# A change to a kernel

A Trainium2 kernel in raw Bass. Each change is traced through the code before it is run; then its result is given, and at the end why.

## The inputs

From the reference program:

~~~python
D_MODEL = 1024
BATCH = 1
SEQ = 256
DEPTH = 1
HGRN_EXPAND = 128
HGRN_WIDTH = D_MODEL
HGRN_HEADS = HGRN_WIDTH // HGRN_EXPAND
HGRN_HEAD_V = HGRN_WIDTH // HGRN_HEADS
HGRN_CHUNK = 16
POOL_WINDOWS = (2, 4, 8, 16)
POOL_GROUPS = len(POOL_WINDOWS)
POOL_WIDTH = D_MODEL
POOL_GROUP_DIM = POOL_WIDTH // POOL_GROUPS
D_FF = 4 * D_MODEL
IN_COLS = 4 * HGRN_WIDTH + POOL_WIDTH + 2 * D_MODEL
DEEPNORM_ALPHA = (2.0 * DEPTH) ** 0.25
DEEPNORM_BETA = (8.0 * DEPTH) ** -0.25
LN_EPS = 1e-5
RMS_EPS = 1e-6
N_MEM = 256
EPS = 1e-6
NEG = -1e30
ROPE_THETA = 10000.0
MOBA_HEADS = 8
MOBA_HD = 64
MOBA_WIDTH = MOBA_HEADS * MOBA_HD
MOBA_BLOCK = 256
MOBA_TOPK = 3
Q_CHUNK = 128
GMLP_GROUPS = 8
GMLP_GD = 64
GMLP_WIDTH = GMLP_GROUPS * GMLP_GD
GMLP_CHUNK = 128
N_BRANCH = 2
IN_COLS_2 = 3 * MOBA_WIDTH + 2 * GMLP_WIDTH + N_BRANCH * D_MODEL
XA_HEADS = 4
XA_HD = 128
XA_WIDTH = XA_HEADS * XA_HD
PEER_HEADS = 8
PEER_NKEYS = 128
PEER_N = PEER_NKEYS * PEER_NKEYS
PEER_DQ = 256
def setup_inputs(seed=0):
    out = dict(first_inputs(seed))
    for name, value in second_inputs(seed + 1).items():
        if name != "x":
            out[name + "_2"] = value
    return out
def setup_inputs(seed=0):
    import zlib
    import numpy as np
    out = dict(_drawn_inputs(seed))
    spreads = {}
    factors = {'lb_logits': 3.216,
     'hgrn_norm_g': 3.805,
     'norm_mix_g_2': 4.353,
     'gmlp_norm_g_2': 6.915,
     'norm_xa_g_2': 8.0,
     'norm_mem_g_2': 8.0,
     'norm_ffn_g_2': 27.84,
     'final_g_2': 31.91}
    for name, (base, spread) in spreads.items():
        noise = np.random.default_rng([zlib.crc32(name.encode()), seed]).standard_normal(out[name].shape)
        drawn = base * np.exp(spread * noise) if base else spread * noise
        out[name] = __import__('jax').numpy.asarray(drawn.astype(out[name].dtype))
    for name, factor in factors.items():
        out[name] = (out[name] * factor).astype(out[name].dtype)
    return out
~~~

## The kernel

This version passes the check below. Parts that the changes do not touch are left out, as marked.

~~~python
from contextlib import ExitStack
import numpy as np
import concourse.bass as bass
import concourse.mybir as mybir
P = 128
T = 256
MT = T // P
D = 1024
DC = D // P
HEADS = 8
CH = 16
NCH = T // CH
# ... lines 13 to 35 left out
BLOCK, RING, GROUPS = {}, {}, {}
_b = _r = 0
for _n, _nb, _ng in STAGES:
    BLOCK[_n], RING[_n], GROUPS[_n] = _b, _r, (_nb, _ng)
# ... lines 40 to 46 left out
def half_end(b, h=1):
    return 2 * b + h + 1
# ... lines 49 to 55 left out
for _n, _p in [("x", 2), ("pooled", 4), ("o", 4), ("m", 4), ("mem", 4), ("ln1", 4), ("h", 16),
# ... lines 57 to 61 left out
for _n, _k in [("kT", 4), ("sc", 4), ("sx", 4), ("U", 2 * NPAIR - 2), ("osum", 1), ("obc", 4), ("memT", 4), ("ln1T", 4),
# ... lines 63 to 80 left out
        self.eng, self.sem, self.n, self.dyn = eng, sem, 0, 0
# ... lines 82 to 111 left out
def build(nc, weights, vecs, consts, xT, x, mem, rows, gws, gbs, subkeys, experts, out):
    ctx = ExitStack()
    with ctx:
# ... lines 115 to 124 left out
        def unit(name, u, shape, dt=F32, off=0):
            size = int(np.prod(shape[1:])) * 4
            o = BASE + SMALL + u * UB + off
            assert o + size <= BASE + SMALL + 24 * UB
            return nc.alloc_sbuf_tensor_at(name, shape, dt, offset=o)
        def sem(name):
            return ctx.enter_context(nc.semaphore(name))
        con = small("con", [P, NCON])
        vec = small("vec", [P, NVEC])
        def C(n):
            o, k = CON[n]
            return con[:, o:o + k]
        ident, ones = C("ident"), C("ones")
        raw = [unit(f"raw{s}", s, [P, DC, 256]) for s in range(4)]
        w_lo = [unit(f"w_lo{s}", s, [P, DC, 256], F32R) for s in range(4)]
        w_hi = [unit(f"w_hi{s}", 4 + s, [P, DC, 256], F32R) for s in range(4)]
        def pair(name, u, chunks, u2=None, off2=0):
# ... lines 142 to 147 stand in the diff
        KE = unit("KE", 16, [P, HEADS, T])
        G = unit("G", 17, [P, HEADS, T])
        EG = unit("EG", 18, [P, HEADS, T])
        KI = unit("KI", 19, [P, HEADS, T])
        VN = unit("VN", 10, [P, MT, HEADS, P])
        KE2 = unit("KE2", 18, [P, HEADS, T])
        KN = unit("KN", 17, [P, MT, HEADS, P])
# ... lines 155 to 158 left out
        PV = unit("PV", 23, [P, DC, T])
        sumA = unit("sumA", 12, [P, DC, T + 16])
        sumB = unit("sumB", 12, [P, 6, T + 16], off=8 * (T + 16) * 4)
        GA = unit("GA", 19, [P, DC, T])
        GB = unit("GB", 16, [P, DC, T])
        SQ = unit("SQ", 20, [P, HEADS, MT, P])
        DG = unit("DG", 17, [P, HEADS * MT, P])
        MB = unit("MB", 14, [P, DC, T])
        AM = unit("AM", 18, [P, 4, 2, T])
        MEM = unit("MEM", 21, [P, MT, D])
        XR = unit("XR", 23, [P, MT, D])
        LNR = unit("LNR", 22, [P, 2, D])
        HT = pair("HT", 14, FF // P, 18)
# ... lines 172 to 177 stand in the diff
        GA2 = unit("GA2", 14, [P, DC, T])
        GB2 = unit("GB2", 15, [P, DC, T])
        QR = unit("QR", 16, [P, 2, 2, T])
        KR = unit("KR", 16, [P, 2, 2, T], off=4096)
        V2 = unit("V2", 17, [P, MT, 512])
        GU = unit("GU", 17, [P, 4, T], off=4096)
        GV = unit("GV", 18, [P, MT, 512])
        WS = unit("WS", 18, [P, 8, P], off=4096)
        R1 = unit("R1", 9, [P, 2, T])
        R2 = unit("R2", 9, [P, 2, T], off=2048)
        AS = unit("AS", 19, [P, 4, 384])
        ATT = unit("ATT", 20, [P, 4, 384])
        AT = pair("AT", 22, 4, 22, 4096)
        GM = pair("GM", 16, 4, 16, 4096)
        GR = unit("GR", 20, [P, 512], off=6144)
        BS = unit("BS", 19, [P, 4, P], off=6144)
        ZB = unit("ZB", 21, [P, 2, 2, MT, P])
        MA = unit("MA", 9, [P, DC, T])
# ... lines 196 to 199 left out
        AXo = pair("AXo", 12, 4, 12, 4096)
        H4 = unit("H4", 10, [P, DC, T])
        PQW = {j: unit(f"PQW{j}", u, [P, DC, 256])
               for j, u in ((2, 14), (3, 15), (4, 7), (5, 4), (6, 9), (7, 13))}
        QP = unit("QP", 20, [P, 2, T], off=6144)
# ... lines 205 to 207 left out
        XO_END = half_end(PQ0 - 1)
# ... lines 209 to 212 left out
        for n, u, j in ((10, 3, 0), (19, 0, 1), (35, 14, 2), (52, 15, 3), (69, 7, 4), (86, 4, 5), (99, 9, 6),
                        (103, 13, 7), (104, 10, 7)):
            OPENED[n] = (u, half_end(PQ0 + j))
# ... lines 216 to 226 left out
        eq0 = unit("eq0", 17, [P, 2, 16, 16], off=4096)
# ... lines 228 to 250 left out
        eq = unit("eq", 20, [P, 2, 16, 16], off=4096)
# ... lines 252 to 260 left out
        psum = ctx.enter_context(nc.psum_tensor("ps", [P, 8, 512], F32))
        def bank(r):
            return psum[:, r % 2, :]
        def aux(a):
            return psum[:, 2 + a % 2, :]
        TURNED = ("ln1T", "h2T")
        def norm_turn(m, q):
            return ("h3Ta", q) if m == 0 else (("h3Tb", "h3Tc")[q], 0)
# ... lines 269 to 275 stand in the diff
        def wait_query(eng, j, m):
            if m:
                eng.wait_ge(gemm_done, half_end(PQ0 + j))
            else:
                eng.wait_ge(half_done, 5 + j)
            return bank(RING["pq"] + QUERIES.index((j, m)))[:, 0:T]
        raw_ready = [sem(f"raw_ready{s}") for s in range(4)]
        hi_ready, lo_ready = sem("hi_ready"), sem("lo_ready")
        split_hi, split_lo = sem("split_hi"), sem("split_lo")
        first_in, gemm_done = sem("first_in"), sem("gemm_done")
        drained = [sem(f"drained{s}") for s in range(2)]
# ... lines 287 to 297 left out
        intra_done, o_done, sq_done, o_var, o_std = (
            sem("intra_done"), sem("o_done"), sem("sq_done"), sem("o_var"), sem("o_std"))
        diag_ready, o_ready, pooled_ready, m_ready = (
            sem("diag_ready"), sem("o_ready"), sem("pooled_ready"), sem("m_ready"))
        mem_sq, mem_ms, mem_sd, mem_z = sem("mem_sq"), sem("mem_ms"), sem("mem_sd"), sem("mem_z")
        ln_var, ln_std, ln_z, ln_op = sem("ln_var"), sem("ln_std"), sem("ln_z"), sem("ln_op")
        x_res = sem("x_res")
# ... lines 305 to 310 stand in the diff
            sem("gv_sq"), sem("gv_ms"), sem("gv_sd"), sem("gv_n"), sem("ws_masked"), sem("gm_ready"))
        m2_ready = sem("m2_ready")
        half_done, xn_sq, xn_ms, xn_sd, xn_r, xn_gain, xt_second = (
            sem("half_done"), sem("xn_sq"), sem("xn_ms"), sem("xn_sd"), sem("xn_r"), sem("xn_gain"),
            sem("xt_second"))
        top_v, top_e, idx_ready = sem("top_v"), sem("top_e"), sem("idx_ready")
        row_in = {u: sem(f"row_in{u}") for u in R}
# ... lines 318 to 323 left out
        def group(eng, stage, j):
            eng.wait_ge(gemm_done, group_end(stage, j))
            return bank(RING[stage] + j)
        def drain(ins, stage, j):
            ins.then_inc(drained[(RING[stage] + j) % 2], 1)
        def wait_drained(eng, stage, j):
            r = RING[stage] + j
            eng.wait_ge(drained[r % 2], r // 2 + 2)
        def wide(eng, stage, n):
            eng.wait_ge(gemm_done, half_end(BLOCK[stage] + WBLOCKS[stage] * (n // 2 + 1) - 1))
            return psum[:, 4 + n, :]
# ... lines 335 to 341 left out
        def has_lo(eng, name, j):
            eng.wait_ge(split_lo, SPLIT[name] + j + 1)
# ... lines 344 to 360 left out
        def v3(ap, n):
            return ap.rearrange("p (a b) -> p a b", a=n)
        block = ctx.enter_context(nc.Block())
        @block.sync
        def _(sp):
            def load_x(h):
                sp.dma_start(XF[:, 4 * h:4 * h + 4, :], xT[:, 4 * h:4 * h + 4, :]).then_inc(x_in[h], 16)
            def load(b, s, after=None):
                if after is not None:
                    sp.wait_ge(gemm_done, after)
# ... lines 371 to 375 left out
            half = DC // 2 * 256
# ... lines 377 to 386 left out
            with sp.Fori(0, BLOCK["xq"] // 4) as i:
                for s in range(4):
                    load(i * 4 + (4 + s), s, i * 8 + half_end(s))
# ... lines 390 to 392 left out
            load(BLOCK["xq"] + 1, (BLOCK["xq"] + 1) % 4, half_end(BLOCK["wo2"] + 1))
# ... lines 394 to 411 left out
        def _(pe):
            def take(s, ready):
                pe.wait_ge(lo_ready, ready)
                return w_hi[s], w_lo[s]
            def free_bank(r):
                pe.wait_ge(drained[r % 2], r // 2 + 1)
            def parts(w, op):
                return ((w[0], op[1]), (w[1], op[0]), (w[0], op[0]))
            def across(dst, w, op, ks, first=True, last=True, k0=0):
                for c in range(2):
                    for i in ks:
                        for n, (a, b) in enumerate(parts(w, op)):
                            mm = pe.matmul(dst[:, c * T:(c + 1) * T], a[:, i, c * P:(c + 1) * P],
# ... lines 425 to 427 left out
                                           skip_group_check=True)
                return mm
            def down(dst, w, op, ks, first=True, last=True, k0=0):
                for m in range(MT):
                    for i in ks:
                        for n, (a, b) in enumerate(parts(w, op)):
                            mm = pe.matmul(dst[:, m * 256:(m + 1) * 256],
# ... lines 435 to 437 left out
                                           skip_group_check=True)
                return mm
            def halves_of(kind, dst, s, op, ready, need=None, first=True, last=True, k0=0, mid=None):
                for h in range(2):
                    if mid and h == 1:
                        mid()
                    w = take(s, ready + h)
                    if need:
                        has_lo(pe, *need[h])
                    kind(dst, w, op, range(4 * h, 4 * h + 4), first and h == 0, last and h == 1, k0
                         ).then_inc(gemm_done, 1)
            def one(stage, j, op, kind, need=None, mid=None):
                r, b = RING[stage] + j, BLOCK[stage] + j
                free_bank(r)
                halves_of(kind, bank(r), b % 4, op, half_end(b, 0), need, mid=mid)
            def query(j, m, hs=(0, 1)):
# ... lines 454 to 456 left out
                for h in hs:
# ... lines 458 to 467 left out
                    if m:
                        mm.then_inc(gemm_done, 1)
# ... lines 470 to 481 left out
            def wide_groups(stage, op, name=None, mid=None):
                for g in range(2):
                    if mid and g == 1:
                        mid()
                    for k in range(WBLOCKS[stage]):
                        b = BLOCK[stage] + WBLOCKS[stage] * g + k
                        for h in range(2):
# ... lines 489 to 491 left out
                            for m in range(MT):
                                for i in (2 * h, 2 * h + 1):
                                    for n, (a, o) in enumerate(parts(w, op)):
                                        mm = pe.matmul(
# ... lines 496 to 499 left out
                                            skip_group_check=True)
                            mm.then_inc(gemm_done, 1)
            def first_of(name):
                return ((name, 1), (name, 3))
            def halves(stage, j, op, kind, need=None):
                b = BLOCK[stage] + j
                for h in range(2):
# ... lines 507 to 511 left out
                    kind(bank(r), w, op, range(4 * h, 4 * h + 4), k0=-4 * h).then_inc(gemm_done, 1)
# ... lines 513 to 555 left out
            def intra(q):
# ... lines 557 to 559 left out
                for h in range(4 * q, 4 * q + 4):
                    dst = psum[:, 4 + h // 2, (h % 2) * T:(h % 2 + 1) * T]
                    for m in range(MT):
                        mm = pe.matmul(dst[:, m * P:(m + 1) * P], VN[:, m, h, :], PT[:, m, h, :],
                                       start=(h % 2 == 0 and m == 0), stop=True,
                                       skip_group_check=True)
                mm.then_inc(intra_done, 1)
            def before(c):
# ... lines 568 to 571 left out
                for h in range(HEADS):
                    t0 = (h % 2) * T + c * PAIR
                    mm = pe.matmul(psum[:, 4 + h // 2, t0:t0 + PAIR], S[:, c % 2, h, :],
                                   Q[:, h, c * PAIR:(c + 1) * PAIR], start=False, stop=True,
                                   skip_group_check=True)
# ... lines 577 to 586 left out
            one("pv", 0, opA, across)
            ke_turn(0)
            ke_turn(1)
            one("pv", 1, opA, across)
            ke_turn(2)
            ke_turn(3)
            one("pv", 2, opA, across)
            scores(0)
            scores(1)
            one("pv", 3, opA, across)
            scores(2)
            scores(3)
            one("og", 0, opA, across)
            cross(0)
            cross(1)
            one("og", 1, opA, across)
            cross(2)
            cross(3)
            one("og", 2, opA, across)
# ... lines 606 to 608 left out
            for n in range(1, NPAIR):
                st, j = [("og", 3), ("ga", 0), ("ga", 1), ("ga", 2), ("ga", 3), ("gb", 0),
                         ("gb", 1)][n - 1]
                one(st, j, opA, across, mid=lambda: before(n))
                if n < NPAIR - 1:
                    adds(n)
            one("gb", 2, opA, across)
# ... lines 616 to 623 left out
            one("gb", 3, opA, across, mid=lambda: head_sums(1).then_inc(aux_done, 1))
            def pool_groups(h):
                b = BLOCK["pool"]
                w = take(b % 4, half_end(b, h))
                for g in (2 * h, 2 * h + 1):
                    has_lo(pe, "pooled", g)
                    r = RING["pool"] + g
                    free_bank(r)
                    mm = across(bank(r), w, opB, range(2 * g, 2 * g + 2))
                mm.then_inc(gemm_done, 1)
# ... lines 634 to 644 left out
            one("wa", 0, opC, across, first_of("o"))
            for j in range(1, 4):
                one("wa", j, opC, across)
# ... lines 648 to 650 left out
            def memory_rest():
                to_across("memT", MEM, 2)
                to_across("memT", MEM, 3)
            wide_groups("wo", opA, "m", memory_rest)
            has_lo(pe, "mem", 3)
            one("xka", 0, opB, across)
            pe.wait_ge(ln_z, 1)
# ... lines 658 to 671 stand in the diff
            def turn_mixed():
                pe.wait_ge(rms_z, 2)
                for j in range(4):
                    to_across("h2T", XN, j)
            one("xkb", 0, opB, across, mid=turn_mixed)
            one("q2", 0, opC, across, first_of("h2"))
            one("q2", 1, opC, across)
            for j in range(2):
                one("k2", j, opC, across)
            for j in range(2):
                one("v2", j, opC, down)
            def att_scores(a):
# ... lines 684 to 687 left out
                for part in range(2):
                    for h in range(4):
                        rw = slice(32 * h, 32 * h + 32)
                        dst = psum[:, 4 + h, :]
                        mm = pe.matmul(dst[:, 0:P], QR[rw, a, part, 0:P], KR[rw, a, part, 0:P],
                                       start=(part == 0), stop=(part == 1), skip_group_check=True)
                        mm = pe.matmul(dst[:, P:3 * P], QR[rw, a, part, P:T], KR[rw, a, part, :],
                                       start=False, stop=(part == 1), skip_group_check=True)
                mm.then_inc(quad_done, 1)
            def att_turn(a):
                pe.wait_ge(att_p, a + 1)
                for h in range(4):
                    for n in range(3):
                        mm = pe.transpose(psum[:, 4 + h, n * P:(n + 1) * P],
                                          AS[:, h, n * P:(n + 1) * P], ident)
                mm.then_inc(quad_done, 1)
            def att_values(a):
# ... lines 705 to 708 left out
                for h in range(4):
# ... lines 710 to 712 left out
                    pe.matmul(o, V2[:, 0, vs], ATT[:, h, 0:T], start=True, stop=False,
                              skip_group_check=True)
                    mm = pe.matmul(o[:, P:T], V2[:, 1, vs], ATT[:, h, T:3 * P], start=False,
                                   stop=True, skip_group_check=True)
                mm.then_inc(aux_done, 1)
            def spatial(n):
                dst = free_aux("z", n)
                for c in range(2):
                    for m in range(MT):
                        for half in range(2):
                            g = 2 * (2 * n + c) + half
                            mm = pe.matmul(dst[64 * half:64 * half + 64,
                                               (c * MT + m) * P:(c * MT + m + 1) * P],
                                           GV[:, m, g * 64:(g + 1) * 64], WS[:, g, :],
                                           start=True, stop=True, skip_group_check=True)
                mm.then_inc(aux_done, 1)
            att_scores(0)
            for j in range(2):
                one("gu", j, opC, across)
            att_turn(0)
            one("gv", 0, opC, down)
            att_scores(1)
            one("gv", 1, opC, down)
            att_values(0)
            one("ga2", 0, opC, across)
            one("ga2", 1, opC, across)
            att_turn(1)
            one("ga2", 2, opC, across)
            att_values(1)
            one("ga2", 3, opC, across)
            one("gb2", 0, opC, across)
            one("gb2", 1, opC, across)
# ... lines 745 to 748 left out
            one("gb2", 2, opC, across)
            one("gb2", 3, opC, across)
            for j in range(2):
                halves("ma", j, AT, across, "at")
            for j in range(2):
                halves("gm", j, GM, across, "gm")
            def side_half(stage, op, g, m, k, h):
# ... lines 756 to 758 left out
                for i in (2 * h, 2 * h + 1):
                    for n, (a, o) in enumerate(parts(w, op)):
                        mm = pe.matmul(psum[:, 4 + 2 * m + g, :], o[:, 4 * k + i, m * P:(m + 1) * P],
# ... lines 762 to 764 left out
                                       skip_group_check=True)
                if m:
                    mm.then_inc(gemm_done, 1)
# ... lines 768 to 773 left out
            def both_sides(stage, op, name):
                nk = WBLOCKS[stage]
                for k in range(nk):
                    b = BLOCK[stage] + k
                    for h in range(2):
                        w = take(b % 4, half_end(b, h))
                        has_lo(pe, name, 2 * k + h)
                        for m in range(MT):
                            for i in (2 * h, 2 * h + 1):
                                for n, (a, o) in enumerate(parts(w, op)):
                                    mm = pe.matmul(psum[:, 4 + 2 * m, :], o[:, 4 * k + i, m * P:(m + 1) * P],
# ... lines 785 to 787 left out
                                                   skip_group_check=True)
                        mm.then_inc(gemm_done, 1)
# ... lines 790 to 796 left out
            def cross_query(m, pieces):
                r = RING["xq"] + m
                for k, h in pieces:
# ... lines 800 to 810 left out
                    if m:
                        mm.then_inc(gemm_done, 1)
# ... lines 813 to 889 left out
            def sums(it, g):
                m = it // 8
                pe.wait_ge(dg_ready, 8 * it + g + 1)
                for k in range(*PICKS[it][g]):
                    rows_ = wait_row(pe, it, k)
                    for n in range(2):
                        mm = pe.matmul(psum[:, 4 + 2 * m + n, :], DIAG[:, k, :],
                                       rows_[:, D + n * 512:D + (n + 1) * 512],
                                       start=(it % 8 == 0 and k == 0), stop=True,
                                       skip_group_check=True)
# ... lines 900 to 932 left out
        def _(act):
            st = Steps(act, act_step)
            def upper(s, in_at, first=False, halves_=(0, 1)):
                for h in halves_:
                    if h or not first:
                        act.wait_ge(raw_ready[s], in_at)
                    else:
                        act.wait_ge(first_in, 16)
                    act.activation(w_hi[s][:, 4 * h:4 * h + 4, :], raw[s][:, 4 * h:4 * h + 4, :],
                                   ACT.Copy).then_inc(hi_ready, 1)
# ... lines 943 to 950 left out
            def evac(stage, j, dst, func, further=True):
                pb = group(act, stage, j)
                drain(act.activation(dst, v3(pb, 2), func), stage, j)
                if further:
                    ahead(BLOCK[stage] + j + 3)
            def hi_of(j, src, op):
                act.activation(two(op, j)[0], src, ACT.Copy).then_inc(split_hi, 1)
            def hi_turned(name, j, op, gain=None):
                pa = batch(act, name, j)
                if gain is None:
                    return act.activation(two(op, j)[0], v3(pa, 2), ACT.Copy).then_inc(split_hi, 1)
                for c in (2 * j, 2 * j + 1):
                    g = vec[:, VEC[gain] + c:VEC[gain] + c + 1]
                    src = pa[:, (c % 2) * T:(c % 2 + 1) * T]
                    ins = act.activation(op[0][:, c, :], src, ACT.Copy, scale=g)
# ... lines 966 to 986 left out
            for j in range(4):
                evac("pv", j, PV[:, 2 * j:2 * j + 2, :], ACT.Copy)
                for n in (2 * j, 2 * j + 1) if j < 2 else ():
                    pa = batch(act, "kT", n)
                    drain_aux(act.activation(KN[:, n // 2, 4 * (n % 2):4 * (n % 2) + 4, :], v3(pa, 4),
                                             ACT.Copy), "kT", n)
            def after_chunks():
                act.wait_ge(o_done, 1)
                act.activation(SQ[:, :, :, :].rearrange("p h m t -> p (h m t)"),
                               psum[:, 4:8, :].rearrange("p a b -> p (a b)"), ACT.Square
                               ).then_inc(sq_done, 1)
                act.dma_start(MEM[:, :, :], mem.rearrange("(m p) d -> p m d", p=P)).then_inc(mem_in, 16)
                for g in range(4):
                    act.wait_ge(pooled_ready, g + 1)
                    hi_of(g, PV[:, 2 * g:2 * g + 2, :], opB)
            for st_, dst in (("og", OG), ("ga", GA), ("gb", GB)):
# ... lines 1003 to 1005 left out
                for j in range(4):
# ... lines 1007 to 1009 left out
                    if (st_, j) == ("gb", 2):
                        act.wait_ge(o_var, 1)
                        act.activation(st16[:, :], st16[:, :], ACT.Sqrt).then_inc(o_std, 1)
                        has_lo(act, "pooled", 3)
# ... lines 1014 to 1020 left out
            for j in range(4):
                act.wait_ge(o_ready, j + 1)
                hi_of(j, OG[:, 2 * j:2 * j + 2, :], opC)
            ahead(31)
            st.sync()
            act.activation(mrs[:, :], msq[:, :], ACT.Copy).then_inc(mem_sq, 1)
# ... lines 1027 to 1029 left out
            for j in range(4):
                ahead(31 + j)
                act.wait_ge(m_ready, j + 1)
                hi_of(j, AM[:, j], opA)
            for j in range(4):
                hi_turned("memT", j, opB, "memg")
# ... lines 1036 to 1039 left out
            ahead(BLOCK["wo"] + 6)
            evac("xka", 0, KX[:, 0:2, :], ACT.Copy, further=False)
            for j in range(4):
                act.wait_ge(ln_op, j + 1)
                hi_of(j, LT[:, j % 2], opC)
                if j == 1:
                    ahead(BLOCK["up"] + 2)
            r0, b0 = RING["up"], BLOCK["up"]
# ... lines 1048 to 1061 stand in the diff
            act.dma_start(LNR[:, :, :], rows[2:4, :].partition_broadcast(P)).then_inc(rows_in, 16)
            ahead(BLOCK["xkb"])
            act.wait_ge(ln_var, 2)
            act.activation(rst[:, :], rst[:, :], ACT.Sqrt).then_inc(ln_std, 1)
            def warm(func):
                st.then(act.activation(lbd[:, 2:3], C("zero"), func))
            def root(n):
                act.wait_ge(rms_ms, n)
                act.activation(rst[:, :], rst[:, :], ACT.Sqrt).then_inc(rms_sd, 1)
            def scaled(n):
                act.wait_ge(rms_rst, n)
                act.activation(XN[:, 1, :], XR[:, 1, :], ACT.Copy, scale=rst[:, 1:2]).then_inc(rms_z, 1)
            act.wait_ge(gemm_done, half_end(BLOCK["down"] + 15))
# ... lines 1075 to 1088 left out
            for j in range(2):
                evac("xv", j, VX[:, :, 256 * j:256 * j + 256], ACT.Copy, further=False)
            for j in range(4):
                hi_turned("h2T", j, opC, "mixg")
                if j == 1:
                    ahead(BLOCK["q2"] + 1)
            evac("xkb", 0, KX[:, 2:4, :], ACT.Copy, further=False)
            ahead(BLOCK["q2"] + 2)
            ahead(BLOCK["v2"] + 1)
            for j in range(2):
                evac("v2", j, V2[:, :, 256 * j:256 * j + 256], ACT.Copy)
# ... lines 1100 to 1110 left out
            def turned(a, n, src, dst):
                act.wait_ge(quad_done, n)
                act.activation(dst, src, ACT.Copy).then_inc(att_t, 1)
# ... lines 1114 to 1117 left out
            turned(0, 2, psum[:, 4:8, 0:384], ATT[:, :, :])
# ... lines 1119 to 1133 left out
            turned(1, 4, psum[:, 4:8, 0:384], ATT[:, :, :])
            for j in range(2, 4):
                evac("ga2", j, GA2[:, 2 * j:2 * j + 2, :], ACT.Sigmoid)
            hi_of(1, v3(batch(act, "pv1"), 2), AT)
# ... lines 1138 to 1144 left out
            for j in range(4):
                act.wait_ge(m2_ready, j + 1)
                hi_of(j, AM[:, j], opC)
                if j:
                    ahead(BLOCK["wo2"] + j - 1)
                else:
                    act.wait_ge(gemm_done, half_end(BLOCK["ma"] + 1))
                    act.dma_start(LNR[:, :, :], rows[5:7, :].partition_broadcast(P)).then_inc(rows2_in, 16)
            ahead(BLOCK["wo2"] + 3)
            act.wait_ge(gemm_done, half_end(BLOCK["gm"] + 1))
# ... lines 1155 to 1168 left out
            def hi_side(m, q):
                act.activation(opB[0][:, 4 * q:4 * q + 4, m * P:(m + 1) * P],
                               v3(batch(act, *norm_turn(m, q)), 4), ACT.Copy).then_inc(split_hi, 1)
            def cross_rows(m):
                if m:
                    act.wait_ge(gemm_done, half_end(xq + 1))
# ... lines 1175 to 1177 left out
                drain(act.activation(QN[:, m, :], bank(RING["xq"] + m), ACT.Copy, scale=rst[:, m:m + 1]),
                      "xq", m)
            def cross_across(m):
                name = ("qTa", "qTb")[m]
                drain_aux(act.activation(QX[:, :, m * P:(m + 1) * P], v3(batch(act, name), 4), ACT.Copy), name)
# ... lines 1183 to 1192 left out
            def cross_turned(m, n):
                act.wait_ge(quad_done, 7 + 4 * m + n)
                act.activation(XT[:, 2 * n:2 * n + 2, :, m * P:(m + 1) * P],
                               psum[:, 4 + 2 * m + n, :].rearrange("p (h s t) -> p h s t", h=2, s=2),
                               ACT.Copy).then_inc(xt_second if n else att_t, 1)
            def values_hi(m):
                act.activation(AXo[0][:, :, m * P:(m + 1) * P], v3(batch(act, ("xpva", "xpvb")[m]), 4),
                               ACT.Copy).then_inc(split_hi, 1)
            def rows_across(name, m):
                drain_aux(act.activation(H4[:, 0:4, m * P:(m + 1) * P], v3(batch(act, name, 0), 4),
# ... lines 1203 to 1241 left out
            def head_scores(j, m):
                name = scores_of(j, m)
                act.wait_ge(xn_r, 3 + m)
                drain_aux(act.activation(SC[:, m, 2 * j:2 * j + 2, :], v3(batch(act, *name)[:, 0:T], 2),
# ... lines 1246 to 1263 left out
            def queries(j, m):
                drain(act.activation(QP[:, :, m * P:(m + 1) * P], v3(wait_query(act, j, m), 2), ACT.Copy),
# ... lines 1266 to 1333 left out
            act.activation(YO[:, 1, 512:D], XN[:, 1, 512:D], ACT.Copy, scale=rst[:, 1:2]).then_inc(fin_z, 1)
        @block.vector
        def _(dve):
            st = Steps(dve, dve_step)
            for s in range(2):
                dve.engine_nop().then_inc(drained[s], 1)
# ... lines 1340 to 1345 left out
            def lo_drained(name, batch_, jb):
                wait_aux(dve, batch_, jb)
                dve.engine_nop().then_inc(split_lo, 1)
# ... lines 1349 to 1362 left out
            def low_half(w, ready, h):
                ks = slice(4 * h, 4 * h + 4)
                dve.wait_ge(hi_ready, ready)
                dve.tensor_tensor(w_lo[w][:, ks, :], raw[w][:, ks, :], w_hi[w][:, ks, :],
                                  ALU.subtract).then_inc(lo_ready, 1)
# ... lines 1368 to 1373 left out
            for h in range(2):
                ks = slice(4 * h, 4 * h + 4)
                dve.wait_ge(x_in[h], 16)
                dve.tensor_copy(opA[0][:, ks, :], XF[:, ks, :]).then_inc(split_hi, 1)
# ... lines 1378 to 1562 left out
            def normed(j):
# ... lines 1564 to 1568 left out
                dve.engine_nop().then_inc(o_ready, 1)
# ... lines 1570 to 1585 left out
            dve.tensor_scalar(mrs[:, :], mrs[:, :], 1.0 / D, RMS_EPS, ALU.mult, ALU.add
# ... lines 1587 to 1593 left out
            for j in range(4):
                pb = group(dve, "wa", j)
                drain(dve.tensor_tensor(AM[:, j], v3(pb, 2), GA[:, 2 * j:2 * j + 2, :], ALU.mult),
                      "wa", j)
                wait_drained(dve, "wa", j)
                dve.tensor_tensor(AM[:, j], AM[:, j], MB[:, 2 * j:2 * j + 2, :], ALU.add
                                  ).then_inc(m_ready, 1)
                lo_of(j, AM[:, j], opA, "m")
                if j < 3:
                    ahead_low(32 + j)
            lo_turned("mem", "memT", 0, opB, "memg")
            ahead_low(35)
            lo_turned("mem", "memT", 1, opB, "memg")
            ahead_low(36)
            def norm(stage, n):
                for j in range(4):
                    if stage == "wo" and j == 2:
                        lo_turned("mem", "memT", 2, opB, "memg")
                        lo_turned("mem", "memT", 3, opB, "memg")
# ... lines 1613 to 1617 left out
                    dve.scalar_tensor_tensor(out=xs, in0=xs, scalar=ALPHA, in1=wide(dve, stage, j),
                                             op0=ALU.mult, op1=ALU.add).then_inc(wide_drained, 1)
# ... lines 1620 to 1625 left out
                dve.tensor_scalar(rst[:, :], mv[:, :, 1], LN_EPS, None, ALU.add).then_inc(ln_var, 1)
# ... lines 1627 to 1634 left out
                if stage == "down":
                    for m in range(MT):
                        dve.scalar_tensor_tensor(
                            out=XR[:, m, :], in0=XR[:, m, :], scalar=rst[:, m:m + 1], in1=LNR[:, 1, :],
                            op0=ALU.mult, op1=ALU.add).then_inc(x_new, 1)
# ... lines 1640 to 1647 left out
            def gain_and_bias(done):
                for m in range(MT):
                    st.then(dve.tensor_tensor(XR[:, m, :], XR[:, m, :], LNR[:, 0, :], ALU.mult))
                    dve.tensor_tensor(XR[:, m, :], XR[:, m, :], LNR[:, 1, :], ALU.add
# ... lines 1652 to 1654 left out
            for j in range(4):
                pa = batch(dve, "ln1T", j)
                if j >= 2:
                    has_lo(dve, "ln1", j - 2)
                for c in (2 * j, 2 * j + 1):
                    ins = dve.tensor_scalar(LT[:, j % 2, c % 2, :], pa[:, (c % 2) * T:(c % 2 + 1) * T],
                                            V("ln1g", c), V("ln1b", c), ALU.mult, ALU.add)
                    if c % 2 == 0:
                        st.do(ins)
                drain_aux(ins, "ln1T", j)
                wait_aux(dve, "ln1T", j)
                dve.engine_nop().then_inc(ln_op, 1)
                if j % 2:
                    lo_of(j - 1, LT[:, 0], opC, "ln1")
                    lo_of(j, LT[:, 1], opC, "ln1")
# ... lines 1670 to 1684 stand in the diff
            ahead_low(BLOCK["down"] + 5)
            dve.wait_ge(x_res, 2)
            norm("down", 2)
            def rms(n):
                dve.wait_ge(rms_sq, n)
                if n > 1:
                    st.then(dve.tensor_reduce(rst[:, :], ssq[:, :, 0:2], AX, ALU.add))
                dve.tensor_scalar(rst[:, :], ssq[:, :, 0] if n == 1 else rst[:, :], 1.0 / D, RMS_EPS,
                                  ALU.mult, ALU.add).then_inc(rms_ms, 1)
# ... lines 1694 to 1704 left out
            rms_across(1, "h2T", "mixg", opC)
# ... lines 1706 to 1708 left out
            for stage, dst in (("q2", QR), ("k2", KR)):
                for j in range(2):
                    ahead_low(BLOCK[stage] + j + 2)
                    pb = group(dve, stage, j)
                    st.do(dve.tensor_tensor(R1[:, :, :], v3(pb, 2), cos, ALU.mult))
                    st.then(dve.tensor_tensor(R2[:, :, :], v3(pb, 2), sin, ALU.mult))
                    st.do(dve.tensor_tensor(dst[:, j, 0, :], R1[:, 0, :], R2[:, 1, :], ALU.subtract))
                    drain(dve.tensor_tensor(dst[:, j, 1, :], R1[:, 1, :], R2[:, 0, :], ALU.add), stage, j)
                    wait_drained(dve, stage, j)
            def att_softmax(a):
                dve.wait_ge(quad_done, 2 * a + 1)
                st.then(dve.scalar_tensor_tensor(
                    out=AS[:, :, :], in0=psum[:, 4:8, 0:384], scalar=float(MHD) ** -0.5,
                    in1=C("amask").rearrange("p (a b) -> p a b", a=1).broadcast_to([P, 4, 384]),
                    op0=ALU.mult, op1=ALU.add))
# ... lines 1724 to 1738 left out
            dve.engine_nop().then_inc(quad_read, 1)
# ... lines 1740 to 1743 left out
            dve.engine_nop().then_inc(quad_read, 1)
# ... lines 1745 to 1749 left out
            def att_out(a):
                pa = batch(dve, f"pv{a}")
                drain_aux(lower(a, v3(pa, 2), AT, "at"), f"pv{a}")
# ... lines 1753 to 1755 left out
            dve.tensor_scalar(ssq[:, :, 2], ssq[:, :, 1], 1.0 / 512, RMS_EPS, ALU.mult, ALU.add
# ... lines 1757 to 1783 left out
            for j in range(4):
# ... lines 1785 to 1787 left out
                drain(dve.tensor_tensor(MA[:, 2 * j:2 * j + 2, :], v3(pb, 2),
                                        GA2[:, 2 * j:2 * j + 2, :], ALU.mult), "ma", j)
            wait_stage(dve, "ma", 4)
            for j in range(4):
                pb = group(dve, "gm", j)
                drain(dve.tensor_tensor(AM[:, j], v3(pb, 2), GB2[:, 2 * j:2 * j + 2, :], ALU.mult),
# ... lines 1794 to 1803 left out
            def residual_side(stage, n, m, g):
                if stage == "wo2" and g == 0:
                    dve.wait_ge(gemm_done, half_end(BLOCK["wo2"] + 1))
                elif m:
                    dve.wait_ge(gemm_done, half_end(BLOCK["wo2"] + 3 if stage == "wo2" else BLOCK["xo"] + g))
# ... lines 1809 to 1811 left out
                dve.tensor_tensor(xs, xs, psum[:, 4 + 2 * m + g, :], ALU.add).then_inc(wide_drained, 1)
# ... lines 1813 to 1823 left out
            def lo_side(m, q):
# ... lines 1825 to 1828 left out
                drain_aux(dve.tensor_tensor(opB[1][sl], v3(pa, 4), opB[0][sl], ALU.subtract), *norm_turn(m, q))
# ... lines 1830 to 1848 left out
            def values_lo(m):
# ... lines 1850 to 1853 left out
                drain_aux(dve.tensor_tensor(AXo[1][:, :, ts], v3(pa, 4), AXo[0][:, :, ts], ALU.subtract), name)
                lo_drained("ax", name, 0)
            def rows_across(name, m):
                drain_aux(dve.tensor_copy(H4[:, 4:8, m * P:(m + 1) * P], v3(batch(dve, name, 1), 4)), name, 1)
# ... lines 1858 to 1951 left out
            def index(it, ks):
                dve.scalar_tensor_tensor(out=IDX[:, it, ks], in0=ef[:, 0, ks], scalar=float(NK), in1=ef[:, 1, ks],
                                         op0=ALU.mult, op1=ALU.add).then_inc(idx_ready, 1)
# ... lines 1955 to 2068 left out
            for g in range(8):
                dot_rows(14, g)
                if g == 1:
                    dve.wait_ge(fin_sq, 1)
                    dve.tensor_scalar(rst[:, 0:1], ssq[:, 0, 0:1], RMS_EPS, None, ALU.add).then_inc(fin_ms, 1)
# ... lines 2074 to 2088 left out
            halves_ = (slice(0, 512), slice(512, D))
# ... lines 2090 to 2093 left out
            for cs in halves_:
                dve.scalar_tensor_tensor(out=XR[:, 1, cs], in0=R[UNIT_OF[255]][:, D + cs.start:D + cs.stop],
                                         scalar=coef[:, 1, 15:16], in1=XR[:, 1, cs],
                                         op0=ALU.mult, op1=ALU.add).then_inc(fin_x, 1)
# ... lines 2098 to 2110 left out
        def _(pool):
# ... lines 2112 to 2114 left out
            def free_slot(n):
# ... lines 2116 to 2119 left out
                elif OPENED[n][1] is not None:
                    pool.wait_ge(gemm_done, OPENED[n][1])
# ... lines 2122 to 2206 left out
~~~

## The check

Each version is built for the chip and then run in the instruction-level simulator with its race detector on. The run must end, and the outputs must be finite and agree with the reference within bounds. A version can fail by a data race, a semaphore race, a deadlock, NaN or inf, wrong values, a read of memory that it has not written, or a refusal by the build. The simulator fills memory that was never written with NaN and refuses most reads of bytes that still belong to an earlier tile.

## Change 1, to the kernel above

~~~diff
--- before.py
+++ after.py
@@ -142,6 +142,7 @@
             return (unit(name + "_hi", u, [P, chunks, T], F32R),
                     unit(name + "_lo", u + 1 if u2 is None else u2, [P, chunks, T], F32R, off=off2))
         opA, opB, opC = pair("opA", 8, DC), pair("opB", 10, DC), pair("opC", 12, DC)
+        both_C = unit("both_C", 12, [P, 2, DC, T], F32R)
         XF = unit("XF", 14, [P, DC, T])
         Q = unit("Q", 14, [P, HEADS, T])
         FK = unit("FK", 15, [P, HEADS, T])
@@ -172,6 +173,7 @@
         RL = unit("RL", 9, [P, 2, 2, T])
         RQ = unit("RQ", 9, [P, 2, 2, T], off=4096)
         LT = unit("LT", 21, [P, 2, 2, T])
+        US = unit("US", 21, [P, 2, 2, T], off=4096)
         KX = unit("KX", 8, [P, XH, T])
         VX = unit("VX", 8, [P, MT, XH * XHD], off=4096)
         XN = unit("XN", 21, [P, MT, D])
@@ -269,7 +271,11 @@
         def aux_bank(name, j):
             if name == "h4Ta":
                 return psum[:, 4 + j, :]
+            if name == "ln1T" and j >= 2:
+                return psum[:, 4 + j, :]
             return psum[:, 2 + j, :] if name in TURNED and j >= 2 else aux(AUX[name] + j)
+        def up_banks(s):
+            return psum[:, 4 + 2 * (s % 2):6 + 2 * (s % 2), :]
         def scores_of(j, m):
             i = QUERIES.index((j, m))
             return ("psa", 0) if i == 0 else ("psb", i - 1) if i < 3 else ("psc", i - 3)
@@ -305,6 +311,7 @@
         rms_sq, rms_ms, rms_sd, rms_z, rms_rst = (
             sem("rms_sq"), sem("rms_ms"), sem("rms_sd"), sem("rms_z"), sem("rms_rst"))
         x_new = sem("x_new")
+        up_copied, up_summed, up_relu = sem("up_copied"), sem("up_summed"), sem("up_relu")
         quad_done, quad_read = sem("quad_done"), sem("quad_read")
         att_max, att_exp, att_p, att_t = sem("att_max"), sem("att_exp"), sem("att_p"), sem("att_t")
         gv_sq, gv_ms, gv_sd, gv_n, ws_masked, gm_ready = (
@@ -658,14 +665,26 @@
             for j in range(4):
                 to_across("ln1T", XR, j)
             b0, r0 = BLOCK["up"], RING["up"]
-            one("up", 0, opC, across, first_of("ln1"))
-            for j in range(1, 4):
-                one("up", j, opC, across)
+            def up_block(s, ready, need=None):
+                dst = up_banks(s)
+                for h in range(2):
+                    w_up, w_down = take((b0 + s) % 4, ready + h)
+                    if need:
+                        has_lo(pe, *need[h])
+                    for c in range(2):
+                        for k in range(4 * h, 4 * h + 4):
+                            pe.matmul(dst[:, c, :], w_up[:, k, c * P:(c + 1) * P], both_C[:, :, k, :],
+                                      start=(k == 0), stop=False, skip_group_check=True)
+                            mm = pe.matmul(dst[:, c, 0:T], w_down[:, k, c * P:(c + 1) * P], both_C[:, 0, k, :],
+                                           start=False, stop=(k == 7), skip_group_check=True)
+                    mm.then_inc(gemm_done, 1)
+            for s in range(4):
+                free_bank(r0 + s)
+                up_block(s, half_end(b0 + s, 0), first_of("ln1") if s == 0 else None)
             with pe.Fori(1, 4) as i:
                 for s in range(4):
-                    b, r = b0 + s, r0 + s
-                    pe.wait_ge(drained[r % 2], i * 2 + (r // 2 + 1))
-                    halves_of(across, bank(r), b % 4, opC, i * 8 + half_end(b, 0))
+                    pe.wait_ge(drained[(r0 + s) % 2], i * 2 + ((r0 + s) // 2 + 1))
+                    up_block(s, i * 8 + half_end(b0 + s, 0))
             wide_groups("down", HT, "h")
             for j in range(2):
                 one("xv", j, opB, down)
@@ -1048,14 +1067,16 @@
             with act.Fori(0, 4) as i:
                 for s in range(4):
                     act.wait_ge(gemm_done, i * 8 + half_end(b0 + s))
+                    act.activation(US[:, s % 2], up_banks(s)[:, :, 0:T], ACT.Copy).then_inc(up_copied, 1)
+                    b = b0 + s + 3
+                    upper(b % 4, i * 16 + 16 * (b // 4 + 1), halves_=(0,))
+                    act.wait_ge(up_summed, i * 4 + (s + 1))
                     act.wait_ge(split_lo, i * 4 + (SPLIT["h"] + s - 1))
-                    act.activation(RL[:, s % 2], v3(bank(r0 + s), 2), ACT.Relu
-                                   ).then_inc(drained[(r0 + s) % 2], 1)
-                    act.wait_ge(drained[(r0 + s) % 2], i * 2 + ((r0 + s) // 2 + 2))
+                    act.activation(RL[:, s % 2], US[:, s % 2], ACT.Relu).then_inc(up_relu, 1)
+                    act.wait_ge(up_relu, i * 4 + (s + 1))
                     act.activation(HT[0][:, bass.ds(i * 8 + 2 * s, 2), :], RL[:, s % 2], ACT.Square
                                    ).then_inc(split_hi, 1)
-                    b = b0 + s + 3
-                    upper(b % 4, i * 16 + 16 * (b // 4 + 1))
+                    upper(b % 4, i * 16 + 16 * (b // 4 + 1), halves_=(1,))
             split_to[0] += 16
             ahead(BLOCK["down"] + 4)
             act.wait_ge(x_res, 2)
@@ -1670,15 +1691,20 @@
             ahead_low(BLOCK["up"] + 2)
             with st.loop(0, 4, 4) as i:
                 for s in range(4):
-                    b = BLOCK["up"] + s + 3
-                    for h in range(2):
-                        low_half(b % 4, i * 8 + half_end(b, h), h)
+                    b, r = BLOCK["up"] + s + 3, RING["up"] + s
+                    dve.wait_ge(up_copied, i * 4 + (s + 1))
+                    dve.tensor_tensor(US[:, s % 2], US[:, s % 2], up_banks(s)[:, :, T:], ALU.add
+                                      ).then_inc(drained[r % 2], 1)
+                    dve.wait_ge(drained[r % 2], i * 2 + (r // 2 + 2))
+                    dve.engine_nop().then_inc(up_summed, 1)
+                    low_half(b % 4, i * 8 + half_end(b, 0), 0)
                     dve.wait_ge(split_hi, i * 4 + (SPLIT["h"] + s + 1))
                     dve.wait_ge(split_lo, i * 4 + (SPLIT["h"] + s))
                     st.then(dve.tensor_tensor(RQ[:, s % 2], RL[:, s % 2], RL[:, s % 2], ALU.mult))
                     cs = bass.ds(i * 8 + 2 * s, 2)
                     dve.tensor_tensor(HT[1][:, cs, :], RQ[:, s % 2], HT[0][:, cs, :], ALU.subtract
                                       ).then_inc(split_lo, 1)
+                    low_half(b % 4, i * 8 + half_end(b, 1), 1)
             low_to[0] += 16
             dve.wait_ge(rows_in, 16)
             gain_and_bias(x_res)
~~~

### Trace

1. The hunks, in order.
 - `both_C`: unit 12, [P,2,DC,T] F32R, laid over opC.
 - `US`: unit 21, offset 4096, [P,2,2,T].
 - `aux_bank`: ln1T j=2,3 move from PSUM banks 4,5 to 6,7. `up_banks(s)` is banks 4,5 for even s and 6,7 for odd s.
 - New semaphores `up_copied`, `up_summed`, `up_relu`.
 - PE: `up_block` replaces `one`/`halves_of(across, ...)` for the up stage.
 - ACT loop: copy to US, half 0 of `upper`, Relu, Square, half 1.
 - DVE loop: add the second half of the banks, increment `drained`, then `low_half` around the lo split.

2. Does `both_C` hold the bytes that opC writes? XF [P,8,256] fp32 is 8192 bytes, one unit. `pair("opC", 12, DC)` puts hi in unit 12 and lo in unit 13. `both_C` takes 16384 bytes, so index 0 is hi and index 1 is lo. The writers are `hi_of(j, LT[:, j % 2], opC)` and `lo_of(..., opC, "ln1")`. Block s=0 waits `first_of("ln1")`, lo 1 for half 0 (chunks 0 to 3) and lo 3 for half 1 (chunks 4 to 7). The names and bytes agree.

3. Is the sum right? In bank c, k=0 has `start=True` over all 512 columns: w_hi·hi in 0:T and w_hi·lo in T:2T. Then w_lo·hi goes onto 0:T with `start=False`. The Trainium skill's PSUM page says a start clears the bits of its 2 KiB bank only, so c=0 and c=1 do not disturb each other; half 1 runs k=4..7 without a start. US takes 0:T and DVE adds T:, which gives all three products. One instruction writes 512 fp32, exactly one bank. The add has one PSUM input and one SBUF input, legal for VectorE. Numerically sound.

4. Does US share bytes with something live? LT is the first 4096 bytes of unit 21. MEM's upper half lies under US, but its transposes precede up on PE, and ACT writes US only after an up `gemm_done`. `HT = pair("HT", 14, FF // P, 18)` has 32 chunks of 1024 bytes, so its lo half is units 18 to 21, and US lies on lo chunks 28 to 31. DVE writes chunks 8i+2s and the next. Chunks 28,29 (US[0]) come at block t=4i+s=14, and 30,31 (US[1]) at t=15. At t=14 DVE first waits split_hi of t=14, which follows `up_relu` 15, so Relu has read US[0]; no later block uses that slot. Block 15 is the same for US[1]. LT's chunks 24 to 27 come at t=12,13, long after its readers. The overlap closes exactly.

5. Inside the loop, can ACT and DVE deadlock or overwrite?
 - t=0: ACT waits gemm_done, copies, `up_copied`=1, makes hi half 0, then waits `up_summed` 1. DVE waits `up_copied` 1, adds, increments `drained`, waits for it, raises `up_summed`, then makes lo half 0, whose hi is already issued. ACT does Relu, Square, hi half 1; DVE waits split_hi, does the lo split, lo half 1. No cycle.
 - t=5: ACT writes RL[1] after split_lo reaches SPLIT+4, lo of t=3, the previous user of that slot. US[1] was read by Relu of t=3, completed under `up_relu` 4.
 - t=15: the same with 16 counts.
 
 `hi_ready` keeps its order, half 0 then half 1. Weight slot (b0+t+3)%4 belonged to block t-1, already finished when gemm_done of t is seen. ACT and DVE do not read one bank together, since the add waits for the copy.

6. Who frees banks 4 to 7 when up starts? The wo sums lie there, read in `norm` before `ln_var`; PE has passed `ln_z` before the transposes. ln1T j=2,3 in banks 6,7 are read by DVE before LT, and lo 3 comes after. Block s=0 uses 4,5, free of ln1T after the move; block s=1 follows half 1 of s=0, which waited lo 3. Closed.

7. Is bank reuse inside up ordered? Block t waits `drained` for ring r0+t-2. That ring has the same t parity, so the same banks. In trip i=1, s=0 the wait is 2+(r0//2+1), met by the add of t=2, banks 4,5. In the last trip block 14 waits for the add of 12, and block 15 for the add of 13. Thus nothing in up waits for the adds of 14 and 15.

8. What happens to banks 4,5 after block 14? The next PE line is `wide_groups("down", HT, "h")`. `wide` reads n at `psum[:, 4 + n, :]` and waits for group n//2, so group 0 fills n=0,1: banks 4,5. Earlier, up used banks 0,1, and this stage needed no wait against it. Now the question is which wait puts down's first write after the copy and add of block 14.

9. The waits visible there are those of `take` and the lo wait named by "h" (its lines are left out). Up has 16 blocks, so down block 0 is b0+16. Block t converts b0+t+3, so b0+16 is converted at t=13: both low halves are issued before DVE starts t=14. `lo_ready` for down block 0 therefore says nothing of t=14. Chunks 0 to 3 of HT come from t=0 and t=1, so a lo wait on them also passes long before. `free_bank` is called only in up and in stages that use `bank`, and no `mid` is passed here. The printed form of such a wait in `both_sides` is `has_lo(pe, name, 2 * k + h)`, which for k=0 asks for lo 0 and 1.

10. So PE may issue block 15 (after the add of 13) and then the first down matmuls, clearing and writing banks 4,5, while ACT's copy of block 14 from `up_banks(2)` or DVE's add from its T: half is still pending. Only down block 1 (b0+17, converted at t=14 after that add) is ordered behind it. Block 15 takes several microseconds of PE time, so the reads may often finish first, but that is timing and not a semaphore. The PSUM page asks for semaphore guarding by bank and quadrant and names simultaneous access a collision.

11. Banks 6,7, read at t=15, are written by down group 1, far behind block b0+18, whose low halves come after the add of 15. That side closes.

12. Weighing: arithmetic, overlays and the ACT/DVE handshake hold. The finding is a missing order between block 14's PSUM readers and down's first writes into banks 4,5. It holds on any schedule as an unordered pair unless the left-out lines of `wide_groups` wait for more than the chunks they read. A race detector is expected to report it before any value comparison matters.

Verdict before the run: it fails with a data race (chance of passing: 21 in 100).

### Result

The version read memory that it had not written, or went out of bounds.

~~~text
RuntimeError: Attempt to read data for sbuf tensor both_C_69 (id: 26) accessed memory that's potentially conflicting with
  - opC_hi_67 (line 129, 
~~~

## Trying a fix

The message says a read through both_C_69 (id 26) touched bytes conflicting with opC_hi_67; it is cut after "line 129", which is the allocation in `unit`. `pair("opC", 12, DC)` allocates units 12 and 13 as two tensors, and `hi_of` and `lo_of` write through those. The added `both_C` line allocates the same 16384 bytes again, and nothing writes through it, so a moving read in `up_block` meets another tensor's bytes. Step 2 compared only addresses. The repair needs one owner for writer and reader: making opC two slices of `both_C` serves every user at once. Besides, step 10's missing order is mended: `free_bank(r0 + 16)` waits for the add of block 14 before down writes banks 4 and 5.

~~~diff
--- before.py
+++ after.py
@@ -142,6 +142,7 @@
             return (unit(name + "_hi", u, [P, chunks, T], F32R),
                     unit(name + "_lo", u + 1 if u2 is None else u2, [P, chunks, T], F32R, off=off2))
-        opA, opB, opC = pair("opA", 8, DC), pair("opB", 10, DC), pair("opC", 12, DC)
+        opA, opB = pair("opA", 8, DC), pair("opB", 10, DC)
         both_C = unit("both_C", 12, [P, 2, DC, T], F32R)
+        opC = (both_C[:, 0, :, :], both_C[:, 1, :, :])
         XF = unit("XF", 14, [P, DC, T])
         Q = unit("Q", 14, [P, HEADS, T])
@@ -686,4 +687,5 @@
                     pe.wait_ge(drained[(r0 + s) % 2], i * 2 + ((r0 + s) // 2 + 1))
                     up_block(s, i * 8 + half_end(b0 + s, 0))
+            free_bank(r0 + 16)
             wide_groups("down", HT, "h")
             for j in range(2):
~~~

opC's writes and reads in units 12 and 13 now go through one tensor at unchanged addresses. The slices keep [P, DC, T] and are indexed as before. The new wait asks for (r0 + 16) // 2 + 1 on the parity of block 14, exactly the count its add reaches, so it cannot deadlock. Left-out lines might need a tensor rather than a slice, and a fault in the rewritten up loop may still be hidden; both weigh lightly. Chance of passing: 77 in 100.

The patched version passed the check.

The run confirms that one owner for opC's writes and the `both_C` reads removes the refusal; the patched version was not run on a chip. That hunk keeps every address and instruction, so the program does the same in units 12 and 13 as before it, and for this fault only the check is quieted. "Step 2 compared only addresses" is false: it compared writers and waits too. `free_bank(r0 + 16)` was not tested alone, and "missing order" guesses at left-out lines of `wide_groups`; it may be more order than needed.

## Why change 1 failed

The rule is the check's own: most reads of bytes that still belong to an earlier tile are refused, whatever the address. Before the change, `across` read `op[0]` and `op[1]`, the same tensors that `hi_of` and `lo_of` had written. For this fault only the checker objects: by the code's offsets the bytes and the hi and lo order are the same before and after, and the waits of `first_of("ln1")` cover the writes.

The trace in hindsight. Step 2 failed. It closed with "The names and bytes agree", but the names do not: the writes go through the opC pair and the reads through `both_C`. It took equal addresses and sufficient waits as enough, and never applied the check's rule on bytes of an earlier tile. Step 12 repeated the error when it said that the overlays hold. `US`, by contrast, is written under its own name before it is read.

Steps 8 to 10 raised a second concern, banks 4,5 after block 14. The deciding lines of `wide_groups` are left out, and the patched version carries a wait there that was not tested alone, so its pass does not settle whether the wait was needed. The failing version stopped earlier, in up. Ranking this concern as the first failure was wrong.

To carry over. When a change lays a second allocated tensor over live bytes to read them in a new shape, check which tensor name wrote them: under this check most reads through the new name fail even if address, layout and waits are right.
